# A change to a kernel

A Trainium2 kernel in raw Bass. Each change is traced through the code before it is run; then its result is given, and at the end why.

## The inputs

From the reference program:

~~~python
D_MODEL = 1024
BATCH = 1
SEQ = 512
DEPTH = 1
DEC_BATCH = 8
DEC_SEQ = 1
PAST_LEN = 512
PAGE_SIZE = 128
D_MIX = D_MODEL
H_A = 6
DK_A = 64
DV_A = 64
CHUNK_A = 64
H_B = 6
DK_B = 32
DV_B = 64
H_C = 4
DH_C = 64
DILATED_PAIRS = ((128, 1), (512, 4), (2048, 16))
QB_C = 128
QB_B = 128
N_GROUPS = 4
EXPERTS_PER_GROUP = 4
N_EXPERTS = N_GROUPS * EXPERTS_PER_GROUP
TOP_K_IN_GROUP = 2
D_FF_E = 512
PLE_DIM = 256
RMS_EPS = 1e-6
MASK_VALUE = -1e30
COL_SIZES = (H_A * DK_A, H_A * DK_A, H_A * DV_A, H_A * DV_A,
             H_B * 2 * DK_B, H_B * 2 * DK_B, H_B * DV_B,
             H_C * DH_C, H_C * DH_C, H_C * DH_C,
             H_C * DH_C, H_C * DH_C, H_C * DH_C,
             H_C * DH_C, H_C * DH_C, H_C * DH_C)
N_IN = 2 * H_A * DK_A + 2 * H_A * DV_A + 2 * H_B * 2 * DK_B + H_B * DV_B + 3 * len(DILATED_PAIRS) * H_C * DH_C
kernel_name = 'hybrid_hgrn2_diffattn_dilated_hmoe_step'
~~~

The reference program's inputs, by name, type and shape:

~~~text
x_prompt: float32 [1, 512, 1024]
x_sample: float32 [8, 1, 1024]
state_hgrn: float32 [1, 8, 6, 64, 64]
cache_k_diff: float32 [1, 40, 128, 6, 2, 32]
cache_v_diff: float32 [1, 40, 128, 6, 64]
cache_win128: float32 [1, 8, 128, 2, 4, 64]
cache_win512: float32 [1, 8, 512, 2, 4, 64]
cache_win2048: float32 [1, 8, 512, 2, 4, 64]
page_table: int32 [8, 4]
p_prompt: float32 [1, 1, 512, 256]
p_sample: float32 [1, 8, 1, 256]
norm_mix: float32 [1, 1024]
w_in: float32 [1, 1024, 4992]
hgrn_lb_logits: float32 [1, 384]
hgrn_norm: float32 [1, 64]
diff_lambda: float32 [1, 4, 32]
diff_norm: float32 [1, 64]
w_out: float32 [1, 1024, 1024]
norm_ffn: float32 [1, 1024]
router_group_w: float32 [1, 1024, 4]
router_group_b: float32 [1, 4]
router_expert_w: float32 [1, 1024, 16]
router_expert_b: float32 [1, 16]
moe_w_gate: float32 [1, 16, 1024, 512]
moe_w_up: float32 [1, 16, 1024, 512]
moe_w_down: float32 [1, 16, 512, 1024]
norm_ple: float32 [1, 1024]
ple_w_gate: float32 [1, 1024, 1024]
ple_w_proj: float32 [1, 256, 1024]
norm_final: float32 [1024]
~~~

## The kernel

This version passes the check below. Parts that the changes do not touch are left out, as marked.

~~~python
import numpy as np
import concourse.bass as bass
from concourse import mybir
from contextlib import ExitStack
F32 = mybir.dt.float32
BF16 = mybir.dt.bfloat16
I32 = mybir.dt.int32
U8 = mybir.dt.uint8
ALU = mybir.AluOpType
ACT = mybir.ActivationFunctionType
AX = mybir.AxisListType
P = 128
D = 1024
DC = D // P
SEQ = 512
NT = SEQ // P
NS = 8
NTOK = SEQ + NS
N_IN = 4992
SLAB = 384
# ... lines 21 to 26 left out
NG = 3
# ... lines 28 to 38 left out
MAXT = NE + (2 * NTOK - NE) // P
CAPW = FF * DC * 2 + D * FC
# ... lines 41 to 47 left out
LN_SPLIT = 2.0 ** -63
C_COL = 7 * SLAB
def tile_rows(i):
    return P if i < NT else NS
# ... lines 52 to 58 stand in the diff
Q_LAG, Q_EVERY = 11, 5
C_PACE = dict(dec_wt=3, dec_v=2)
KR_EARLY = 4
def projection_units():
    units = []
    for s in ORDER:
# ... lines 65 to 78 left out
        units.append(("SM", s, 0, SLAB, None))
        units[-1], units[-2] = units[-2], units[-1]
    out = []
    for n, un in enumerate(units):
        out.append(un)
        if n and units[n - 1][0] == "SM":
            out.append(("SS", units[n - 1][1], 0, SLAB, None))
    if out[-1][0] == "SM":
        out.append(("SS", out[-1][1], 0, SLAB, None))
    return out
def unit_marks(units):
    last = {sl: max(u for u in range(len(units)) if units[u][1] == sl and units[u][0] != "SS") for sl in range(NSLAB)}
# ... lines 91 to 98 left out
def schedule(units):
    last, summed = unit_marks(units)
    steps, todo = [], [(u, c, c + PART) for u, un in enumerate(units) for c in ((0,) if un[0] == "SS" else range(0, DC, PART))]
    def project_one():
        u, c0, c1 = todo.pop(0)
        steps.append(("proj", u, c0, c1))
        at = ORDER.index(units[u][1])
        if u == last[units[u][1]] and c1 == DC and at + 2 < NSLAB:
            steps.append(("slab", at + 2))
            if at < 8:
                steps.extend([("copy", 1 + x, at) for x in range(2)])
            elif at < 10:
                steps.extend([("copy", 0, 4 * (at - 8) + x) for x in range(4)])
# ... lines 112 to 114 left out
    def weave(seq, share):
        owed = 0
        for st in seq:
            steps.append(st)
            if st[0] in PE_STEPS:
# ... lines 120 to 123 left out
    steps += [("slab", 0), ("slab", 1)]
    project(max(last[1], summed[1]))
    steps.append(("samp_t",))
    project(last[1] + 2)
    steps.append(("act_fn",))
    project(last[1] + 4)
    steps.append(("log_f",))
    project(max(last[2], summed[2]))
    steps.append(("state_in",))
# ... lines 133 to 136 left out
    for i in range(NT):
        h += [("io_a", i), ("lev_mm", i, 0), ("io_b", i)]
        for l in range(1, LEVELS + 1):
# ... lines 140 to 143 left out
            if l == 3:
                h.append(("kt", i))
# ... lines 146 to 149 left out
        project_one()
    steps.append(("dst_o",))
    steps.append(("state_out",))
# ... lines 153 to 174 stand in the diff
    beside.update({("dec_v", 5 + 3 * i): ("ro", i) for i in range(NT)})
    keys, at_q = [("dec_q", b) for b in range(NS)], None
    fresh = True
    stop = len(units)
    owed = 0
    for k, st in enumerate(d):
        steps.append(st)
        owed += D_SHARE
# ... lines 183 to 185 left out
        if at_q is None and todo[0][0] > summed[11]:
            at_q = k + Q_LAG
            steps += [("q_out",), ("cached", 0, 0), ("cached", 1, 0)]
        if at_q is not None and keys and k >= at_q:
            b = keys[0][1]
            steps.append(keys.pop(0))
            steps.append(("cached", b + 2, 0) if b + 2 < NS else ("cached", b + 2 - NS, 1))
            at_q = k + Q_EVERY
        if fresh and todo[0][0] > summed[12]:
            fresh = False
            steps.append(("dec_new",))
        if st == ("d_t", nd - 2):
            steps += [("dec_q", b) for _, b in keys] + [("cached", b + 2 - NS, 1) for _, b in keys]
            keys = []
            steps.append(("dec_soft",))
    assert not fresh and todo
    def beside_units():
        kind = side.pop(0)
        steps.append(kind)
        if kind[0] == "dec_v" and kind[1] % 2 and kind[1] // 2 + 2 < NS:
            steps.append(("cached", kind[1] // 2 + 2, 1))
        if kind in beside:
            steps.append(beside.pop(kind))
        return kind[0]
    free = 0
    for k, st in enumerate(c):
# ... lines 212 to 217 stand in the diff
            if not todo:
                steps.append(("outputs",))
                free = k + 1
# ... lines 221 to 224 left out
    steps.append(("dec_out",))
    late = [("krows", u) for u in range(KR_EARLY, n_kr)]
    for i in range(NT):
        steps += [("mt", i)] + late[:1]
        late = late[1:]
        if i == 0:
            steps.append(("dec_join",))
    return steps + late + [("dec_sum",), ("ro", NT)]
def key_row_units():
    out = []
    for i in range(NT):
        out.append((i, (1, 2)))
    return out + [(i, None) for i in range(NT)] + [(NT - 1, (0,))]
def hybrid_kernel(nc, a, o):
    ctx = ExitStack()
    with ctx:
        def sb(name, shape, dt=F32):
            return ctx.enter_context(nc.sbuf_tensor(name, shape, dt))
# ... lines 243 to 247 left out
        EXPERT = sb("EXPERT", [P, 2 * CAPW])
        slab = [EXPERT[:, k * DC * SLAB:(k + 1) * DC * SLAB].rearrange("p (c n) -> p c n", c=DC) for k in range(2)]
        at0 = 2 * DC * SLAB
        cF = EXPERT[:, at0:at0 + 12 * SEQ].rearrange("p (g q t) -> p g q t", g=NG, q=4)
        at0 += 12 * SEQ
        iT = EXPERT[:, at0:at0 + NT * SLAB].rearrange("p (i n) -> p i n", i=NT)
        at0 += NT * SLAB
        gT = EXPERT[:, at0:at0 + (NT + 1) * SLAB].rearrange("p (i n) -> p i n", i=NT + 1)
        at0 += (NT + 1) * SLAB
        bvT = EXPERT[:, at0:at0 + NT * SLAB].rearrange("p (i n) -> p i n", i=NT)
        at0 += NT * SLAB
        cvT = EXPERT[:, at0:at0 + NT * NG * 256].rearrange("p (g i n) -> p g i n", g=NG, i=NT)
        at0 += NT * NG * 256
        stS = EXPERT[:, at0:at0 + NS * SLAB // 2].rearrange("p (b c v) -> p b c v", b=NS, c=3)
        at0 += NS * SLAB // 2
        kdil = [EXPERT[:, at0 + k * NG * 256:at0 + (k + 1) * NG * 256].rearrange("p (g n) -> p g n", g=NG)
                for k in range(2)]
        at0 += 2 * NG * 256
        S = EXPERT[:, at0:at0 + SLAB].rearrange("p (c n) -> p c n", c=3)
        at0 += SLAB
        blk = EXPERT[:, at0:at0 + P]
        at0 += P
        Sadd = EXPERT[:, at0:at0 + SLAB].rearrange("p (c n) -> p c n", c=3)
        at0 += SLAB
        xS = EXPERT[:, at0:at0 + DC * 32].rearrange("p (c t) -> p c t", c=DC)
        at0 += DC * 32
        assert at0 <= 2 * CAPW, at0
        xT = sb("xT", [P, DC, NTOK])
        XM = sb("XM", [P, NT + 1, D])
        samp_ = sb("samp", [P, N_IN])
        samp = samp_[0:NS, :]
        aF_ = sb("aF", [P, 9 * NTOK])
        aF = aF_[:].rearrange("p (a c t) -> p a c t", a=3, c=3)
        qF, bF, kF = aF[:, 0], aF[:, 1], aF[:, 2]
        dF_ = sb("dF", [P, 6 * SEQ])
# ... lines 283 to 289 stand in the diff
        ident = sb("ident", [P, P])
        ones = sb("ones", [P, P])
        identb = sb("identb", [P, P], BF16)
        mband = sb("mband", [P, 2 * P], BF16)
        mres = sb("mres", [P, 2 * P], BF16)
        fst = sb("fst", [P, 152])
        lmask = sb("lmask", [P, LEVELS, P], U8)
        small = sb("small", [P, 512])
        gains = sb("gains", [P, 27])
        npage = sb("npage", [1, NS * PAGES], I32)
        hg = sb("hg", [P, 64])
        dg = sb("dg", [P, 64])
        lamb = sb("lamb", [P, 4 * 32])
        ps = ctx.enter_context(nc.psum_tensor("ps", [P, 8, 512], F32))
# ... lines 304 to 314 left out
        lnb = small[:, 48:49]
        tmp = small[:, 64:128]
        one_col = small[:, 400:440]
# ... lines 318 to 324 stand in the diff
        k0 = 2 * PAGES * SLAB
        st0 = 2 * DC * SLAB + 12 * SEQ + 2 * NT * SLAB + (NT + 1) * SLAB + NT * NG * 256
        qrep = [aF_[:, k0:k0 + NQ], EXPERT[:, st0:st0 + NQ]]
        SC = aF_[:, k0 + NQ:k0 + NQ + 96].rearrange("p (g r) -> p g r", g=NG)
        SD = EXPERT[:, 2 * DC * SLAB + 12 * SEQ + 1152:2 * DC * SLAB + 12 * SEQ + 1536].rearrange("p (j r) -> p j r", j=PAGES)
        RD = aF_[0:96, k0:k0 + PAST + 1]
        RC = aF_[0:32, k0 + PAST + 1:k0 + PAST + 1 + NDIL + NG]
        rosq = aF_[:, 9 * NTOK - 2 * SLAB:9 * NTOK]
        assert k0 + PAST + 1 + NDIL + NG <= 9 * NTOK - 2 * SLAB
# ... lines 334 to 340 stand in the diff
        prodC += [EXPERT[0:96, 5 * D + k * 256:5 * D + (k + 1) * 256] for k in range(2)]
        PTf = PT[:].rearrange("p a n -> p (a n)")
        prodD = xT[:].rearrange("p c t -> p (c t)")[:, DC * NTOK - NS * SLAB:].rearrange("p (b n) -> p b n", b=NS)
        prodD_ = [prodD[:, b] for b in range(NS)]
        ds = EXPERT[:, 2 * DC * SLAB + 12 * SEQ:2 * DC * SLAB + 12 * SEQ + NT * SLAB]
# ... lines 346 to 363 left out
        names = """act_seq dve_seq pool_seq cload nload consts rstd_ok xn_ok xt_pe xt_ok gain_pe gain_ok unit_pe unit_ok outs
            tab_ok row_in row_exp samp_t_pe samp_t_ok prep_e prep_f prep_ln prep_ok
            lev_d lev_e lev_q lev_pe lev_cp io_d io_e io_ok kt_pe kt_ok h_out_pe h_out_ok h_st_pe h_st_ok
            d_s_pe d_max d_exp d_a d_t_pe d_t_ok d_o_pe d_o_ok c_s_pe c_max c_exp c_t_pe c_t_ok c_o_pe c_o_ok res_ok res_st res_ld mg_d mg_e
            kr_pe kr_ok  stload kused bq_ok q_st dec_row pv_pe pv_ok dec_pe row_ok
            ot_pe dec_done vb_pe kv_ok s_new s_o_pe s_o_ok
            ro_sq ro_e ro_ok mt_pe mt_ok woload woload_last wo_pe hres_ok n2_e u_ok u_st ut_pe ut_ok rl_pe  rt_e gexp
# ... lines 371 to 373 left out
        S_ = {n: sem(n) for n in names}
# ... lines 375 to 381 left out
        yload = [sem(f"yload{k}") for k in range(2)]
        W = [EXPERT[:, k * CAPW:(k + 1) * CAPW] for k in range(2)]
        wg_ = [w[:, 0:DC * FF].rearrange("p (c n) -> p c n", c=DC) for w in W]
# ... lines 385 to 390 stand in the diff
        wflat = wk[:].rearrange("p a n -> p (a n)")
        xg = [aflat[:, k * D:(k + 1) * D] for k in range(2)]
        xgT = [aflat[:, (2 + k) * D:(3 + k) * D].rearrange("p (c t) -> p c t", c=DC) for k in range(2)]
        hb = [dflat[:, k * FF:(k + 1) * FF] for k in range(2)]
        hT = [dflat[:, (2 + k) * FF:(3 + k) * FF].rearrange("p (c t) -> p c t", c=FC) for k in range(2)]
        yb_ = [wflat[:, k * D:(k + 1) * D] for k in range(2)]
        Ub = [wflat[:, k * D:(k + 1) * D] for k in range(3)]
        Urow = [Ub[0], Ub[1], samp_[:, N_IN - D:N_IN], Ub[2], dflat[:, 10 * P:10 * P + D]]
        RT = [aflat[:, k * D:(k + 1) * D].rearrange("p (c t) -> p c t", c=DC) for k in range(4)]
        u2d = dram("u2d", [NTOK, D])
        q_d = dram("q_d", [NS, NQ])
        Yd = dram("Yd", [MAXT * P, D])
# ... lines 403 to 421 left out
        before = take(4, 4)
# ... lines 423 to 446 left out
        assert off[0] <= N_IN, off[0]
        ple_ = EXPERT[:, 0:DC * D].rearrange("p (c n) -> p c n", c=DC)
        nfin = EXPERT[:, DC * D:(DC + 1) * D]
        q0 = CAPW
        hnT = [EXPERT[:, q0 + k * D:q0 + (k + 1) * D].rearrange("p (c t) -> p c t", c=DC) for k in range(2)]
        q0 += 2 * D
        sig = [EXPERT[:, q0 + k * D:q0 + (k + 1) * D] for k in range(2)]
# ... lines 454 to 456 left out
        for base, n_rows in ((z0, PP_EARLY), (CAPW + DC * FF, T5 - PP_EARLY)):
            plp_.append(EXPERT[:, base:base + PC * D].rearrange("p (c n) -> p c n", c=PC))
            base += PC * D
            prow += [EXPERT[:, base + k * PLE:base + (k + 1) * PLE] for k in range(n_rows)]
            base += n_rows * PLE
            pTt.append([EXPERT[:, base + k * PLE:base + (k + 1) * PLE].rearrange("p (c t) -> p c t", c=PC) for k in range(2)])
        assert base + 2 * PLE <= CAPW + 2 * DC * FF
        SEQ_P = (0, NT, 1, 2, 3)
        PG_AT = {(0, 0): 1, (0, 1): 2, (2, 0): 3, (1, 1): 4, (2, 1): 5, (3, 0): 6, (3, 1): 7, (4, 0): 8, (4, 1): 9}
        junk = wflat[:, 2 * D:3 * D]
        xflat = xT[:].rearrange("p c t -> p (c t)")
        pproj = [xflat[:, k * D:(k + 1) * D] for k in range(NT)] + [samp_[:, N_IN - D:N_IN]]
        assert off[0] <= N_IN - D
        ybuf = [[aflat[:, k * D:(k + 1) * D] for k in range(2)], [aflat[:, (2 + k) * D:(3 + k) * D] for k in range(2)]]
# ... lines 471 to 473 left out
        STEPS = schedule(UNITS)
        H_END = STEPS.index(("state_out",))
        LATER = {UNITS[st[1]][1] for st in STEPS[H_END:] if st[0] == "proj" and UNITS[st[1]][0] == "SM" and st[2] == 0}
# ... lines 477 to 486 stand in the diff
        mgw = [fst[:, 64 + 24 * k:88 + 24 * k] for k in range(2)]
        def cols(ap):
            return ap.rearrange("p (s r) -> p r s", r=4)
# ... lines 490 to 504 left out
        def _(sp):
# ... lines 506 to 514 left out
            def load_slab(at):
# ... lines 516 to 518 left out
                sp.dma_start(slab[at % 2], w[:, :, sl * SLAB:(sl + 1) * SLAB]).then_inc(slabload[at % 2], 16)
            def copy(g, b):
# ... lines 521 to 523 left out
            def state_in():
                st = a["state_hgrn"][0].rearrange("b (c e) k v -> e k b c v", e=2)
                for e in range(2):
                    for c in range(3):
                        sp.dma_start(stS[64 * e:64 * e + 64, :, c], st[e, :, :, c]).then_inc(S_["stload"], 16)
            def state_out():
                sp.wait_ge(S_["h_st_ok"], NT)
                st = o["state_hgrn_prompt"][0, 0].rearrange("(c e) k v -> e k c v", e=2)
                for e in range(2):
                    sp.dma_start(st[e], S[64 * e:64 * e + 64, :, 64 * e:64 * e + 64]).then_inc(S_["q_st"], 16)
                st = o["state_hgrn_sample"][0].rearrange("b (c e) k v -> e k b c v", e=2)
                sp.wait_ge(S_["s_new"], 1)
                for e in range(2):
                    for c in range(3):
                        sp.dma_start(st[e, :, :, c], stS[64 * e:64 * e + 64, :, c]).then_inc(S_["q_st"], 16)
            def q_out():
# ... lines 540 to 547 left out
            def cached(b, kv):
# ... lines 549 to 562 left out
                for g in range(NG):
                    r = (P, P, 32)[g]
                    src = wins[g][0, b].rearrange("(r s) k h d -> r s k (h d)", s=DIL[g])[:, 0, kv]
                    sp.dma_start(kdil[buf][0:r, g], src).then_inc(ld, 16)
                if kv == 0:
                    sp.dma_start(qrep[buf], q_d[b:b + 1, :].to_broadcast([P, NQ])).then_inc(ld, 16)
# ... lines 569 to 575 stand in the diff
                    c = C_COL + g * 768 + 256
                    out(o["win_sample"][g][0, :, WIN[g] - 1].rearrange("b k h d -> b (k h d)"), samp[:, c:c + 512])
                for i in range(NT):
                    out(o["v_diff_prompt"][0, 0, i * P:(i + 1) * P].rearrange("t h d -> t (h d)"), bvT[:, i])
                    for g in range(NG):
                        lo = i * P - (SEQ - WIN[g])
                        if lo >= 0:
# ... lines 583 to 589 stand in the diff
                    does[step](*arg)
            n_out = outs[0]
            wo = a["w_out"][0].rearrange("(c p) n -> p c n", p=P)
            sp.wait_ge(S_["c_s_pe"], NCU // 2)
            sp.wait_ge(S_["kr_pe"], KR_EARLY)
            for c in range(WO_NOW, DC):
                sp.dma_start(wout_[c], wo[:, c]).then_inc(S_["woload_last"], 16)
# ... lines 597 to 601 left out
            wsrc = dict(wg=a["moe_w_gate"][0].rearrange("e (c p) n -> p (e c) n", p=P),
                        wu=a["moe_w_up"][0].rearrange("e (c p) n -> p (e c) n", p=P),
                        wd=a["moe_w_down"][0].rearrange("e (c p) n -> p (e c) n", p=P))
            nch = dict(wg=DC, wu=DC, wd=FC)
            wdst = dict(wg=wg_, wu=wu_, wd=wd_)
# ... lines 607 to 641 left out
            sp.dma_start(nfin, a["norm_final"].rearrange("(o n) -> o n", o=1).to_broadcast([P, D])).then_inc(S_["pleload"], 16)
# ... lines 643 to 653 left out
        def _(pool):
# ... lines 655 to 712 left out
            def c_pv(n):
                kind, x, c = CU[n]
                if kind == "res" and c == 1:
                    pool.wait_ge(S_["res_ok"], x + 1)
                    pool.dma_start(res_d.rearrange("(s r) n -> r s n", r=4)[x], resid[:, x]).then_inc(S_["res_st"], 16)
                    if x == NT - 1:
                        pool.wait_ge(S_["res_st"], 16 * NT)
                        back_ = res_d.rearrange("(i p) n -> p i n", p=P)
                        pool.dma_start(XM[:, 0:NT, 2 * SLAB:D], back_[:, :, 0:256]).then_inc(S_["res_ld"], 16)
                        pool.dma_start(resn, back_[:, :, 256:CW]).then_inc(S_["res_ld"], 16)
            does = dict(krows=krows, c_pv=c_pv)
# ... lines 724 to 763 left out
        def _(act):
# ... lines 765 to 775 left out
            for i in range(NT + 1):
# ... lines 777 to 780 left out
                s.activation(rstd[0:r, i:i + 1], ssq[0:r, i:i + 1], ACT.Exp, scale=-0.5).then_inc(S_["rstd_ok"], 1)
# ... lines 782 to 790 left out
            s.activation(lb, lb, ACT.Exp).then_inc(S_["row_exp"], 1)
            act.wait_ge(S_["row_in"], 3)
            s.activation(tmp[:, 0:2], tmp[:, 0:2], ACT.Exp).then_inc(S_["row_exp"], 1)
            def proj(u, k0, k1):
# ... lines 795 to 812 left out
                else:
                    g, c = at
                    if g < 2:
                        dst = aF[:, g, c, 0:SEQ]
# ... lines 817 to 823 left out
            def samp_t():
                act.wait_ge(S_["samp_t_pe"], 1)
                s.activation(aF[:, 0:2, :, SEQ:NTOK].rearrange("p a c t -> p (a c) t"),
# ... lines 827 to 834 left out
            def log_f():
                s.preload_act_table_set("natural_log")
                for c in range(3):
                    act.wait_ge(S_["prep_f"], c + 1)
                    fb = wk[:].rearrange("p a n -> p (a n)")[:, c * NTOK:(c + 1) * NTOK]
# ... lines 840 to 846 left out
            def lev_e(j):
                act.wait_ge(S_["lev_d"], j + 1)
                B = 2 ** (j % LEVELS)
                Dv = work[:, (j % 2) * SLAB:(j % 2 + 1) * SLAB].rearrange("p (n e t) -> p n e t", e=2, t=B)
                s.activation(Dv[:, :, 1], Dv[:, :, 1], ACT.Exp)
                s.activation(Dv[:, :, 0], Dv[:, :, 0], ACT.Exp, scale=-1.0).then_inc(S_["lev_e"], 1)
            def io_a(i):
# ... lines 854 to 856 left out
                s.activation(work2[:, 768:1152].rearrange("p (c t) -> p c t", c=3), rows_of(bF, i), ACT.Exp)
                s.activation(work2[:, 1152:1536], work2[:, 1152:1536], ACT.Exp, scale=-1.0).then_inc(S_["io_e"], 1)
# ... lines 859 to 868 left out
                             ACT.Copy).then_inc(S_["h_out_ok"], 1)
            def d_s(n):
                act.wait_ge(S_["d_max"], n + 1)
# ... lines 872 to 881 stand in the diff
            def d_t(n):
                K = (n // HB + 1) * P
                act.wait_ge(S_["d_t_pe"], n + 1)
                if n >= 2:
                    act.wait_ge(S_["d_o_pe"], n - 1)
                s.activation(PT[:, n % 2, 0:K], ps[:, 6, 0:K], ACT.Copy).then_inc(S_["d_t_ok"], 1)
            def d_pv(n):
# ... lines 889 to 892 left out
            def stats(n):
                kind, x, c = CU[n]
                if kind == "res":
                    return resid[:, x, 256 + 2 * c:258 + 2 * c], resid[:, x, 260 + 2 * c:262 + 2 * c]
                return bst[:, x, 2 * c:2 * c + 2], bst[:, x, HC + 2 * c:HC + 2 * c + 2]
# ... lines 898 to 910 stand in the diff
                N = 2 * unit_keys(n) * P
                act.wait_ge(S_["c_t_pe"], n + 1)
                if n >= 2:
# ... lines 914 to 917 left out
            def c_pv(n):
                kind, x, c = CU[n]
                if kind == "res" and c == 1:
                    act.wait_ge(S_["c_o_pe"], n + 1)
                    s.activation(resid[:, x, 0:256], ps[:, 7, 0:256],
                                 ACT.Copy).then_inc(S_["res_ok"], 1)
                if kind == "band" and c == 1:
                    act.wait_ge(S_["mg_d"], x + 1)
                    g_ = mgw[x % 2]
                    s.activation(g_[:, 0:2 * HC], g_[:, 0:2 * HC], ACT.Exp).then_inc(S_["mg_e"], 1)
            def krows(u):
# ... lines 929 to 934 left out
                stage = kst[u]
                w = SLAB if groups is None else 256 * len(groups)
                s.activation(stage[:, 0:w], ps[:, u % 2, 0:w], ACT.Copy).then_inc(S_["kr_ok"], 1)
            def dec_soft():
                act.wait_ge(S_["row_ok"], 1)
                s.activation(RD, RD, ACT.Exp, bias=st96[:, 0:1], accum_out=st96[:, 1:2])
                s.activation(RC, RC, ACT.Exp, bias=st32[:, 0:1], accum_out=st32[:, 1:2]).then_inc(S_["row_exp"], 1)
# ... lines 942 to 945 left out
            def dst_v(b):
                if b == 0:
                    act.wait_ge(S_["h_st_ok"], NT)
                    act.wait_ge(S_["h_out_pe"], NT)
                    s.activation(fex, bF[:, :, SEQ:NTOK], ACT.Exp).then_inc(S_["row_exp"], 1)
            def ro(i):
# ... lines 952 to 954 left out
                s.activation(q, q, ACT.Exp, scale=-0.5).then_inc(S_["ro_e"], 1)
            def mt(i):
                r = tile_rows(i)
                act.wait_ge(S_["mt_pe"], i + 1)
                s.activation(xT[:, :, i * P:i * P + r] if i < NT else xS[:, :, 0:NS],
                             ps[:, MT_BANK[i]:MT_BANK[i] + 2, :].rearrange("p b (c t) -> p (b c) t", c=4)[:, :, 0:r],
                             ACT.Copy).then_inc(S_["mt_ok"], 1)
            does = dict(proj=proj, samp_t=samp_t, act_fn=act_fn, log_f=log_f, gate_fn=gate_fn, lev_e=lev_e, io_a=io_a, kt=kt, h_out=h_out, d_s=d_s,
                        d_t=d_t, d_pv=d_pv, c_s=c_s, c_t=c_t, c_pv=c_pv, krows=krows, dec_soft=dec_soft, dst_v=dst_v,
                        dec_out=dec_out, ro=ro, mt=mt)
            for step, *arg in STEPS:
                if step in does:
                    does[step](*arg)
            mt(NT)
            def inv_rms(i, sem_name):
# ... lines 970 to 973 left out
                s.activation(rstd[0:r, i:i + 1], ssq[0:r, i:i + 1], ACT.Exp, scale=-0.5).then_inc(S_[sem_name], 1)
# ... lines 975 to 1009 left out
            s.activation(t4, t4, ACT.Exp).then_inc(S_["gexp"], 1)
            act.wait_ge(S_["rt_e"], 2)
            s.activation(e2, e2, ACT.Exp).then_inc(S_["gexp"], 1)
# ... lines 1013 to 1052 left out
            def rms(p, ready, sem_name):
# ... lines 1054 to 1058 left out
                s.activation(rstd[0:r, i:i + 1], ssq[0:r, i:i + 1], ACT.Exp, scale=-0.5).then_inc(S_[sem_name], 1)
# ... lines 1060 to 1100 left out
        def _(dve):
# ... lines 1102 to 1132 left out
            v.tensor_copy(xS[:, :, 0:NS], xT[:, :, SEQ:NTOK]).then_inc(S_["xt_ok"], 1)
# ... lines 1134 to 1174 left out
            def act_fn():
# ... lines 1176 to 1178 left out
                v.tensor_tensor(kF, kF, f2(omlb, NTOK), ALU.mult).then_inc(S_["prep_ok"], 1)
# ... lines 1180 to 1214 left out
            def lev_q(j):
# ... lines 1216 to 1222 left out
                E = work[:, (j % 2) * SLAB:(j % 2 + 1) * SLAB].rearrange("p (c n e t) -> p c n e t", c=3, n=N, e=2)
                QK = work[:, (2 + j % 2) * SLAB:(3 + j % 2) * SLAB].rearrange("p (c n e t) -> p c n e t", c=3, n=N, e=2)
# ... lines 1225 to 1231 left out
            def lev_cp(i, l):
# ... lines 1233 to 1236 left out
                for e in range(2):
                    att = work2[:, e * SLAB:(e + 1) * SLAB].rearrange("p (c t) -> p c t", c=3)
                    src = ps[:, 2 + 2 * (k % 2) + e, 0:SLAB].rearrange("p (c t) -> p c t", c=3)
                    if l == 0:
                        last = v.tensor_tensor(att, src, ident[:].unsqueeze(1).to_broadcast([P, 3, P]), ALU.mult)
# ... lines 1242 to 1258 left out
            def h_state(i):
# ... lines 1260 to 1266 left out
                    v.tensor_tensor(S, S, Sadd, ALU.add).then_inc(S_["h_st_ok"], 1)
                else:
                    dve.wait_ge(S_["consts"], 5)
# ... lines 1270 to 1283 stand in the diff
            def weigh(n):
# ... lines 1285 to 1291 stand in the diff
                v.scalar_tensor_tensor(out=W[:, 0:K], in0=W[:, SEQ:SEQ + K], scalar=r[:, 1:2], in1=W[:, 0:K],
                                       op0=ALU.mult, op1=ALU.add).then_inc(S_["d_a"], 1)
            def c_s(n):
                kind, x, c = CU[n]
                K = unit_keys(n) * P
                dve.wait_ge(S_["c_s_pe"], n + 1)
                nm = resid[:, x, 256 + 2 * c:258 + 2 * c] if kind == "res" else bst[:, x, 2 * c:2 * c + 2]
                v.tensor_reduce(nm, ps[:, 4 - 2 * (n % 2):6 - 2 * (n % 2), 0:K], AX.X, ALU.max,
                                negate=True).then_inc(S_["c_max"], 1)
            def c_pv(n):
# ... lines 1302 to 1320 left out
                out = XM[:, x, 2 * SLAB:D]
# ... lines 1322 to 1331 left out
            def dec_new():
                dve.wait_ge(S_["unit_ok"], SUMU[12] + 1)
                seq(v.tensor_reduce(hms, ident[0:96, 0:96].rearrange("p (b r) -> p r b", b=NS), AX.X, ALU.add))
                seq(v.tensor_reduce(mB, ident[0:96, 0:96].rearrange("p (b r) -> p b r", b=NS), AX.X, ALU.add))
                seq(v.tensor_reduce(hsel, ident[0:32, 0:32].rearrange("p (b r) -> p r b", b=NS), AX.X, ALU.add))
                seq(v.tensor_reduce(mC, ident[0:32, 0:32].rearrange("p (b r) -> p b r", b=NS), AX.X, ALU.add))
# ... lines 1338 to 1346 left out
                seq(v.tensor_tensor(MD.rearrange("p (b r) -> p b r", b=NS), snd.unsqueeze(1).to_broadcast([NS, NS, 12]),
                                    f2(ident[0:NS, 0:NS], 12), ALU.mult))
                for g in range(NG):
                    last = v.tensor_tensor(MC[:, g], snc[:, g].unsqueeze(1).to_broadcast([NS, NS, HC]),
                                           f2(ident[0:NS, 0:NS], HC), ALU.mult)
# ... lines 1352 to 1481 left out
            does = dict(act_fn=act_fn, log_f=log_f, gate_fn=gate_fn, lev_d=lev_d, lev_q=lev_q, lev_cp=lev_cp, io_a=io_a, io_b=io_b, h_state=h_state,
# ... lines 1483 to 1640 left out
            def yhalf(j1, b, n_st):
# ... lines 1642 to 1644 left out
                v.tensor_copy(yb_[b][:, FF:D], ps[:, 7, :]).then_inc(S_["yb_ok"], 1)
# ... lines 1646 to 1707 left out
        def _(pe):
# ... lines 1709 to 1711 left out
            t.transpose(ps[:, 7, 0:27], work2[0:27, 0:P], ident[0:27, 0:27]).then_inc(S_["gain_pe"], 1)
# ... lines 1713 to 1751 left out
            def lev_mm(i, l):
# ... lines 1753 to 1757 left out
                else:
                    j = i * LEVELS + l - 1
                    pe.wait_ge(S_["lev_q"], j + 1)
                    L = R = work[:, (2 + j % 2) * SLAB:(3 + j % 2) * SLAB].rearrange("p (c t) -> p c t", c=3)
# ... lines 1762 to 1769 left out
            def kt(i):
# ... lines 1771 to 1773 left out
                for c in range(3):
                    last = t.transpose(ps[:, 7, c * P:(c + 1) * P], work2[:, 1152 + c * P:1152 + (c + 1) * P], ident[:])
# ... lines 1776 to 1796 left out
            def d_s(n):
                i, h = divmod(n, HB)
                K = (i + 1) * P
# ... lines 1800 to 1806 left out
                for m in range(2):
                    r = slice(64 * e + 32 * m, 64 * e + 32 * m + 32)
                    t.matmul(ps[:, 2 + 2 * (n % 2) + m, 0:K], dF[r, 0, c, i * P:(i + 1) * P], dF[r, 1, c, 0:K],
                             start=True, stop=False)
                for m in range(2):
                    last = t.matmul(ps[:, 2 + 2 * (n % 2) + m, i * P:K], identb[:], mband[:, P:2 * P],
                                    start=False, stop=True)
                last.then_inc(S_["d_s_pe"], 1)
            def d_t(n):
                i = n // HB
                pe.wait_ge(S_["d_a"], n + 1)
                if n >= 1:
                    pe.wait_ge(S_["d_t_ok"], n)
# ... lines 1820 to 1826 stand in the diff
                pe.wait_ge(S_["d_t_ok"], n + 1)
                if h == 0:
                    if i:
# ... lines 1830 to 1836 left out
            def c_s(n):
                kind, x, c = CU[n]
                K = unit_keys(n) * P
# ... lines 1840 to 1847 left out
                for g in ((1, 2) if kind == "res" else (0,)):
                    for e in range(2):
                        r = slice(64 * e, 64 * e + 64)
                        to = ps[:, 4 - 2 * (n % 2) + e, (g - 1) * P:g * P] if g else ps[:, 4 - 2 * (n % 2) + e, 0:K]
                        keys = cF[r, g, 2 + c, own] if g else cF[r, g, 2 + c, (x + 1) * P - K:(x + 1) * P]
                        t.matmul(to, cF[r, g, c, own], keys, start=(g < 2), stop=False)
                for e in range(2):
                    last = t.matmul(ps[:, 4 - 2 * (n % 2) + e, 0:K], identb[:],
                                    mres[:] if kind == "res" else mband[:, 2 * P - K:2 * P], start=False, stop=True)
                last.then_inc(S_["c_s_pe"], 1)
            def c_t(n):
# ... lines 1859 to 1861 left out
                else:
                    pe.wait_ge(S_["d_t_ok"], NT * HB)
                nk = unit_keys(n)
# ... lines 1865 to 1871 stand in the diff
                pe.wait_ge(S_["c_t_ok"], n + 1)
                if n == 0:
                    pe.wait_ge(S_["d_o_ok"], NT)
# ... lines 1875 to 1889 left out
            def krows(u):
# ... lines 1891 to 1902 left out
                for k, b in enumerate(blocks):
                    last = t.transpose(ps[:, u % 2, k * P:(k + 1) * P], b, ident[:])
                last.then_inc(S_["kr_pe"], 1)
            def dec_soft():
# ... lines 1907 to 1909 left out
                for j in range(PAGES):
                    t.transpose(ps[0:96, 2, j * P:(j + 1) * P], SD[:, j, :], ident[:])
                t.transpose(ps[0:32, 3, 0:P], SC[:, 0, :], ident[:])
                t.transpose(ps[0:32, 3, P:2 * P], SC[:, 1, :], ident[:])
                t.transpose(ps[0:32, 3, 2 * P:2 * P + 32], SC[0:32, 2, :], ident[0:32, 0:32])
# ... lines 1915 to 1919 left out
            def dec_wt():
                pe.wait_ge(S_["dec_row"], 2)
                pe.wait_ge(S_["kr_ok"], KR_EARLY)
                for j in range(PAGES):
                    t.transpose(ps[:, 0, j * 96:(j + 1) * 96], RD[:, j * P:(j + 1) * P], ident[0:96, 0:96])
                t.transpose(ps[:, 1, 0:32], RC[:, 0:P], ident[0:32, 0:32])
                t.transpose(ps[:, 1, 32:64], RC[:, P:2 * P], ident[0:32, 0:32])
                t.transpose(ps[0:32, 1, 64:96], RC[:, 2 * P:2 * P + 32], ident[0:32, 0:32])
# ... lines 1928 to 1948 left out
            def dec_v(u):
# ... lines 1950 to 1954 left out
                if win:
                    for g in range(NG):
                        r = (P, P, 32)[g]
                        last = t.matmul(ps[32 * g:32 * g + 32, 1, 0:256], ACz[0:r, g, b], kdil[b % 2][0:r, g],
# ... lines 1959 to 1979 left out
            def mt(i):
# ... lines 1981 to 1983 left out
                if i == 0:
                    pe.wait_ge(S_["c_exp"], NCU)
                    pe.wait_ge(S_["res_st"], 16 * NT)
# ... lines 1987 to 1991 left out
                for c in range(DC):
                    last = t.transpose(ps[:, b + c // 4, (c % 4) * P:(c % 4) * P + r], XM[0:r, i, c * P:(c + 1) * P],
                                       ident[0:r, 0:r])
                last.then_inc(S_["mt_pe"], 1)
            does = dict(proj=proj, samp_t=samp_t, lev_mm=lev_mm, kt=kt, h_out=h_out, h_state=h_state, d_s=d_s,
                        d_t=d_t, d_pv=d_pv, c_s=c_s, c_t=c_t, c_pv=c_pv, krows=krows, dec_soft=dec_soft,
                        dec_wt=dec_wt, dst_v=dst_v, dst_o=dst_o, dec_v=dec_v, dec_out=dec_out, dec_join=dec_join, mt=mt)
            for step, *arg in STEPS:
                if step in does:
                    does[step](*arg)
            def rows_to_columns(src, r, bank):
                for c in range(DC):
# ... lines 2004 to 2010 stand in the diff
                        last = t.matmul(ps[32 * (c % 4):32 * (c % 4) + 32, bank + hf, :], cols[:, c, 0:32],
                                        w[c][:, hf * 512:(hf + 1) * 512], start=(c < 4), stop=(c >= 4))
                last.then_inc(S_["sp_pe"], 1)
# ... lines 2014 to 2018 left out
            def wout(p, piece):
# ... lines 2020 to 2025 left out
                for c in (range(DC), range(DC // 2), range(DC // 2, DC))[piece]:
                    if p == 0 and piece == 0 and c == WO_NOW:
                        pe.wait_ge(S_["woload_last"], 16 * (DC - WO_NOW))
                    last = t.matmul(ps[:, 2 + 2 * (p % 2) + hf, :], xT[:, c, i * P:(i + 1) * P],
# ... lines 2030 to 2253 left out
~~~

## The check

Each version is built for the chip and then run in the instruction-level simulator with its race detector on. The run must end, and the outputs must be finite and agree with the reference within bounds. A version can fail by a data race, a semaphore race, a deadlock, NaN or inf, wrong values, a read of memory that it has not written, or a refusal by the build. The simulator fills memory that was never written with NaN and refuses most reads of bytes that still belong to an earlier tile.

## Change 1, to the kernel above

~~~diff
--- before.py
+++ after.py
@@ -52,7 +52,7 @@
 PART = 2
 PE_STEPS = ("lev_mm", "kt", "h_out", "h_state", "dst_v", "dst_o")
 H_SHARE = 1.6
-D_SHARE = 1.6
+D_SHARE = 1.55
 C_SHARE = 2
 NEW_FILL = 4
 ORDER = (0, 1, 2, 4, 5, 6, 7, 9, 11, 8, 10, 12, 3)
@@ -153,22 +153,22 @@
     project(last[6])
     nd = NT * HB
     d = []
-    for n in range(nd + 2):
+    for n in range(nd + 3):
         if n < nd:
             d.append(("d_s", n))
-        if 1 <= n <= nd:
-            d.append(("d_t", n - 1))
-        if n >= 2:
-            d.append(("d_pv", n - 2))
+        if 2 <= n < nd + 2:
+            d.append(("d_t", n - 2))
+        if n >= 3:
+            d.append(("d_pv", n - 3))
     c = []
     nc_ = 4 * NT
-    for n in range(nc_ + 2):
+    for n in range(nc_ + 3):
         if n < nc_:
             c.append(("c_s", n))
-        if 1 <= n <= nc_:
-            c.append(("c_t", n - 1))
-        if n >= 2:
-            c.append(("c_pv", n - 2))
+        if 2 <= n < nc_ + 2:
+            c.append(("c_t", n - 2))
+        if n >= 3:
+            c.append(("c_pv", n - 3))
     n_kr = len(key_row_units())
     side = [("krows", u) for u in range(KR_EARLY)] + [("dec_wt",)] + [("dec_v", u) for u in range(2 * NS)]
     beside = {("dec_v", 1): ("gate_fn",), ("dec_v", 3): ("gate_mul",)}
@@ -212,6 +212,8 @@
         steps.append(st)
         if k == 1:
             steps.append(("dec_norm",))
+        if st == ("c_pv", 2 * NT):
+            steps.append(("w_more",))
         if todo:
             for _ in range(min(C_SHARE, len(todo))):
                 project_one()
@@ -283,7 +285,7 @@
         dF = dF_[:].rearrange("p (a c t) -> p a c t", a=2, c=3)
         rw = sb("rw", [P, DC, 20])
         rbias = sb("rbias", [P, 20])
-        kspare = sb("kspare", [P, SEQ])
+        spart = sb("spart", [P, SLAB])
         wk = sb("wk", [P, 2, 3 * SEQ])
         work, work2 = wk[:, 0], wk[:, 1]
         PT = sb("PT", [P, 2, SEQ])
@@ -318,7 +320,10 @@
         sel4 = small[:, 184:192]
         NDIL = 2 * P + 32
         stK = work2.rearrange("p (b c v) -> p b c v", b=NS, c=3)
-        part = [kdil[0].rearrange("p g n -> p (g n)")[:, 0:SLAB], work[:, 2 * SEQ:2 * SEQ + SLAB]]
+        part = [kdil[0].rearrange("p g n -> p (g n)")[:, 0:SLAB], spart[:]]
+        wrow = wk[:].rearrange("p a n -> p (a n)")
+        dP = [wrow[:, k * 2 * SEQ:(k + 1) * 2 * SEQ] for k in range(3)]
+        cP = [wk[:, 0, 0:SEQ], wk[:, 1, 0:SEQ], wk[:, 0, SEQ:2 * SEQ]]
         kpage = [aF_[:, k * PAGES * SLAB:(k + 1) * PAGES * SLAB].rearrange("p (j n) -> p j n", j=PAGES)
                  for k in range(2)]
         NQ = SLAB + NG * 256
@@ -334,7 +339,7 @@
         ADz = EXPERT[:, st0:st0 + PAGES * NS * 32].rearrange("p (j b r) -> p j b r", j=PAGES, b=NS)
         z1 = st0 + NS * SLAB // 2 + 2 * NG * 256
         ACz = EXPERT[:, z1:z1 + NG * NS * 32].rearrange("p (g b r) -> p g b r", g=NG, b=NS)
-        kst = [wk[:, k, 2 * SEQ:3 * SEQ] for k in range(2)] + [EXPERT[:, 6 * D - SEQ:6 * D], kspare[:]]
+        kst = [wk[:, k, 2 * SEQ:3 * SEQ] for k in range(2)] + [EXPERT[:, 6 * D - SEQ:6 * D], wk[:, 1, SEQ:2 * SEQ]]
         late_ = [EXPERT[:, z1 + k * SLAB:z1 + (k + 1) * SLAB] for k in range(2)]
         kst += [late_[u % 2] for u in range(KR_EARLY, 2 * NT + 1)]
         prodC = [dF_[0:96, b * 256:(b + 1) * 256] for b in range(6)]
@@ -385,6 +390,7 @@
         wu_ = [w[:, DC * FF:2 * DC * FF].rearrange("p (c n) -> p c n", c=DC) for w in W]
         wd_ = [w[:, 2 * DC * FF:].rearrange("p (c n) -> p c n", c=FC) for w in W]
         WO_NOW = 5
+        WO_FIRST = DC * SLAB // D
         wout_ = [EXPERT[:, x * D:(x + 1) * D] for x in (0, 1, 2, 3, 4, 8, 9, 10)]
         aflat = aF_[:]
         dflat = dF_[:]
@@ -477,10 +483,8 @@
         PART0_LAST = max(SUMU[sl] for sl in range(NSLAB) if sl not in LATER)
         CU = dilated_units()
         NCU = len(CU)
-        xflat0 = xT[:].rearrange("p c t -> p (c t)")
         CW = 256 + 2 * HC
-        assert NT * CW <= DC * NTOK - NS * SLAB
-        resid = xflat0[:, 0:NT * CW].rearrange("p (r n) -> p r n", r=NT)
+        resid = EXPERT[:, DC * SLAB:DC * SLAB + NT * CW].rearrange("p (r n) -> p r n", r=NT)
         res_d = dram("res_d", [SEQ, CW])
         resn = fst[:, 0:32].rearrange("p (i n) -> p i n", i=NT)
         bst = fst[:, 32:64].rearrange("p (i n) -> p i n", i=NT)
@@ -569,7 +573,8 @@
             def outputs():
                 sp.wait_ge(S_["unit_ok"], NU)
                 wo = a["w_out"][0].rearrange("(c p) n -> p c n", p=P)
-                sp.dma_start(EXPERT[:, 0:WO_NOW * D].rearrange("p (c n) -> p c n", c=WO_NOW), wo[:, 0:WO_NOW]).then_inc(S_["woload"], 16)
+                sp.dma_start(EXPERT[:, 0:WO_FIRST * D].rearrange("p (c n) -> p c n", c=WO_FIRST),
+                             wo[:, 0:WO_FIRST]).then_inc(S_["woload"], 16)
                 out(o["k_diff_sample"].rearrange("l b t h m d -> (l b t) (h m d)"), samp[:, 5 * SLAB:6 * SLAB])
                 out(o["v_diff_sample"].rearrange("l b t h d -> (l b t) (h d)"), samp[:, 6 * SLAB:7 * SLAB])
                 for g in range(NG):
@@ -583,7 +588,12 @@
                             rows_ = (o["win_prompt"][g][0, 0, lo:lo + P, 1].rearrange("t h d -> t (h d)") if g == 0 else
                                      o["win_prompt"][g][0, 0, :, 1].rearrange("(s r) h d -> r s (h d)", r=4)[i])
                             out(rows_, cvT[:, g, i])
-            does = dict(slab=load_slab, copy=copy, state_in=state_in, state_out=state_out, q_out=q_out, cached=cached,
+            def w_more():
+                sp.wait_ge(S_["res_st"], 16 * NT)
+                wo = a["w_out"][0].rearrange("(c p) n -> p c n", p=P)
+                sp.dma_start(EXPERT[:, WO_FIRST * D:WO_NOW * D].rearrange("p (c n) -> p c n", c=WO_NOW - WO_FIRST),
+                             wo[:, WO_FIRST:WO_NOW]).then_inc(S_["woload"], 16)
+            does = dict(w_more=w_more, slab=load_slab, copy=copy, state_in=state_in, state_out=state_out, q_out=q_out, cached=cached,
                         outputs=outputs)
             for step, *arg in STEPS:
                 if step in does:
@@ -872,10 +882,10 @@
                 if n == 0:
                     act.wait_ge(S_["s_new"], 1)
                 K = (n // HB + 1) * P
-                if n >= 2:
-                    act.wait_ge(S_["d_t_pe"], n - 1)
+                if n >= 3:
+                    act.wait_ge(S_["d_t_pe"], n - 2)
                 for m in range(2):
-                    last = s.activation(wk[:, n % 2, m * SEQ:m * SEQ + K], ps[:, 2 + 2 * (n % 2) + m, 0:K], ACT.Exp,
+                    last = s.activation(dP[n % 3][:, m * SEQ:m * SEQ + K], ps[:, 2 + 2 * (n % 2) + m, 0:K], ACT.Exp,
                                         bias=negm[:, 2 * (n % 2) + m:2 * (n % 2) + m + 1],
                                         accum_out=den[:, 2 * (n % 2) + m:2 * (n % 2) + m + 1])
                 last.then_inc(S_["d_exp"], 1)
@@ -898,13 +908,13 @@
             def c_s(n):
                 K = unit_keys(n) * P
                 act.wait_ge(S_["c_max"], n + 1)
-                if n < 2:
+                if n < 3:
                     act.wait_ge(S_["d_t_pe"], NT * HB)
                 else:
-                    act.wait_ge(S_["c_t_pe"], n - 1)
+                    act.wait_ge(S_["c_t_pe"], n - 2)
                 nm, dn = stats(n)
                 for e in range(2):
-                    last = s.activation(wk[:, n % 2, e * 2 * P:e * 2 * P + K], ps[:, 4 - 2 * (n % 2) + e, 0:K], ACT.Exp,
+                    last = s.activation(cP[n % 3][:, e * 2 * P:e * 2 * P + K], ps[:, 4 - 2 * (n % 2) + e, 0:K], ACT.Exp,
                                         bias=nm[:, e:e + 1], accum_out=dn[:, e:e + 1])
                 last.then_inc(S_["c_exp"], 1)
             def c_t(n):
@@ -1270,14 +1280,14 @@
                     v.tensor_tensor(S, src, bm, ALU.mult).then_inc(S_["h_st_ok"], 1)
                 dve.wait_ge(S_["h_st_ok"], i + 1)
             def d_s(n):
-                if n:
-                    weigh(n - 1)
                 K = (n // HB + 1) * P
                 dve.wait_ge(S_["d_s_pe"], n + 1)
                 if n >= 2:
                     dve.wait_ge(S_["d_exp"], n - 1)
                 v.tensor_reduce(negm[:, 2 * (n % 2):2 * (n % 2) + 2], ps[:, 2 + 2 * (n % 2):4 + 2 * (n % 2), 0:K],
                                 AX.X, ALU.max, negate=True).then_inc(S_["d_max"], 1)
+                if n:
+                    weigh(n - 1)
             def d_t(n):
                 if n == NT * HB - 1:
                     weigh(n)
@@ -1285,7 +1295,7 @@
                 K = (n // HB + 1) * P
                 dve.wait_ge(S_["d_exp"], n + 1)
                 r = rec[:, 2 * (n % 2):2 * (n % 2) + 2]
-                W = wk[:, n % 2, :]
+                W = dP[n % 3]
                 seq(v.reciprocal(r, den[:, 2 * (n % 2):2 * (n % 2) + 2]))
                 seq(v.tensor_scalar(r[:, 1:2], r[:, 1:2], nlam, None, ALU.mult))
                 seq(v.tensor_scalar(W[:, 0:K], W[:, 0:K], r[:, 0:1], None, ALU.mult))
@@ -1820,7 +1830,7 @@
                 else:
                     pe.wait_ge(S_["s_o_ok"], 1)
                 for k in range(i + 1):
-                    last = t.transpose(ps[:, 6, k * P:(k + 1) * P], wk[:, n % 2, k * P:(k + 1) * P], ident[:])
+                    last = t.transpose(ps[:, 6, k * P:(k + 1) * P], dP[n % 3][:, k * P:(k + 1) * P], ident[:])
                 last.then_inc(S_["d_t_pe"], 1)
             def d_pv(n):
                 i, h = divmod(n, HB)
@@ -1865,7 +1875,7 @@
                 for e in range(2):
                     for k in range(nk):
                         last = t.transpose(ps[:, 6, (e * nk + k) * P:(e * nk + k + 1) * P],
-                                           wk[:, n % 2, e * 2 * P + k * P:e * 2 * P + (k + 1) * P], ident[:])
+                                           cP[n % 3][:, e * 2 * P + k * P:e * 2 * P + (k + 1) * P], ident[:])
                 last.then_inc(S_["c_t_pe"], 1)
             def c_pv(n):
                 kind, x, c = CU[n]
@@ -2004,7 +2014,7 @@
                     last = t.transpose(ps[:, bank + c // 4, (c % 4) * P:(c % 4) * P + r], src[0:r, c * P:(c + 1) * P],
                                        ident[0:r, 0:r])
                 return last
-            pe.wait_ge(S_["woload"], 16)
+            pe.wait_ge(S_["woload"], 32)
             def sample_product(cols, w, bank):
                 for hf in range(2):
                     for c in range(DC):
~~~

### Trace

1. Hunks in order.
- `D_SHARE` goes from 1.6 to 1.55.
- The d and c lists delay `d_t`/`c_t` by two units and the pv steps by three.
- A step `w_more` follows `("c_pv", 8)`.
- `kspare` [P,512] becomes `spart` [P,384], and `part[1]` moves to it.
- `dP` is three slots of 1024 over `wk`, and `cP` is three slots of 512.
- `kst[3]` moves to `wk[:, 1, 512:1024]`.
- `WO_FIRST` is 3.
- `resid` moves from xT to EXPERT[3072:4128].
- The first `woload` DMA is split in two.
- ACT waits for the exps and the PE transposes follow the three slots.
- DVE issues the max of unit n before `weigh(n-1)`.
- PE waits for `woload` 32.

2. Lists. Old and new d both hold 72 entries. `("d_t", 22)` stood at index 1+2+63+1 = 67. The new order gives 1+1+2+63 = 67 before step 24, whose first entry is d_t(22), so index 67 again. Projection owed by then falls from about 108.8 to 105.4. Can `assert not fresh and todo` fail? A smaller share only leaves more todo. Whether slab 12 is passed depends on left-out unit counts. The old `resid` in xT columns 0:1056 was written by DVE at c_s(0), in columns 256:258, so work remaining then could hardly include a read of those columns. That suggests slab 3 was already under way, and about four more parts do not reach back to slab 12 if slab 3 has several units of four parts.

3. Slots of dP. `wk` holds 3072 columns and the slots are 0:1024, 1024:2048 and 2048:3072. For n=0,1,2 nothing in D used them before. For n=3, `d_t_pe` >= 1 says the transposes of unit 0 are finished. Those waited for `d_a` 1, so the upper half read by weigh(0) is finished too. For n=23 (slot 2) the wait is 21, which is unit 20, slot 2. The counts match.

4. `den` and `negm` still have two slots. Could exp(n+1) overwrite den slot (n-1)%2 before weigh(n-1) reads it? exp(n+1) waits for `d_max` n+2. That reduce is in DVE d_s(n+1), behind weigh(n-1), whose reciprocal is inside `seq`. For negm, reduce n waits for `d_exp` n-1, so exp(n-2) has read it. Both are closed.

5. Deadlock in D. At step n PE issues d_s(n), d_t(n-2), d_pv(n-3). d_t(n-2) needs weigh(n-2), which is issued by DVE in d_s(n-1). weigh(n-1) needs exp(n-1), which needs max(n-1), already issued, and `d_t_pe` n-3, from PE step n-2. The last one, weigh(23), is in d_t(23), after weigh(22) in d_s(23). No cycle appears. PT and bank 6 keep their `d_t_ok`/`d_o_pe` waits, and the order of d_t against d_pv is unchanged.

6. New D columns of wk: 1024:1536 and 2560:3072. Who held them? `fb` in `log_f`, the level products in `work` 768:1536, the exponentials in `work2[:, 768:1152]` and the kt operand in `work2`, and `stK`. exp(0) waits for `s_new`. The sample state update follows the H work through `h_st_ok` and `h_out_pe` in `dst_v`. The old `part[1]` at 1024:1408 was a live conflict with dP[1], and the move to `spart` removes it. The size falls by 512 bytes a partition.

7. C slots: flat 0:512, 1536:2048, 512:1024. Units 0,1,2 wait for `d_t_pe` 24. Unit 3 waits for `c_t_pe` 1 and unit 15 for 13 (unit 12, slot 0). Each exp covers at most 256+256 columns, inside 512. Staging buffers are 1024:1536, 2560:3072 and 2048:2560, disjoint from cP. ACT reaches krows only after its own c_s(0), hence after all D transposes. Later reuse of 2048:2560 by `Ub[2]` needs the output DMA of u=3 finished. `kst[1]` lies in the same `Ub[2]`, so a guard for that existed, but its count is in left-out lines.

8. `resid` at 3072:4128 lies in slab[1] (3072:6144). Could projection still read it? ORDER index 11 (slab 12) uses slab[1], and index 12 (slab 3) uses slab[0]. The assert says todo has passed summed[12], which comes after slab 12's last unit, since SM is swapped one place forward and SS follows the unit behind it. So PE issued all slab[1] reads before c_s(0). The Trainium skill's TensorE page says matmuls start and complete in program order, so `c_s_pe` 1, awaited by DVE before it writes nm, covers them. ACT's copy waits for `c_o_pe`. `kst[2]` at 5632 and prodC at 5120 lie beyond 4128.

9. `w_more` writes 3072:5120. `res_st` 64 is four complete DMAs, so resid has been read. The Trainium skill's DMA page says the full increment means the transfer has landed. The ACT readers and the DVE writer of the stats precede `res_ok`. Could SP block for ever? Pool issues the fourth store at the last res c_pv; band merging needs `resn`, so res units come first, n=0..7, before c_pv(8). Any cached load that PE needs earlier stands before `w_more` in the common step list. With at most a few parts left and two projected per c step, `outputs` comes first too, and even the reverse order would not matter for the total.

10. `woload` 32: two DMAs share the semaphore, but PE waits only for the whole sum, so mixed partial counts cannot satisfy it early. The first DMA writes 0:3072, slab[0], after `unit_ok` NU. The second leaves 5120 on untouched. Together they supply chunks 0..4, and 8..10 still come from `woload_last`.

11. PSUM: score banks stay 2..5 with two slots. The max of n now runs before weigh(n-1), but exp still follows the max through `d_max`. PE's reuse wait is left out and its condition is not altered by the diff. No new bank sharing arises.

12. Weighing. The riskiest new access is `resid` on slab[1] while projection of the last slab continues. It is closed by `fresh` together with PE order and `dve.wait_ge(S_["c_s_pe"], n + 1)`. Residual risk is the reuse of `kst[3]` under `Ub[2]`, and the schedule counts that cannot be formed. The printed lines point to a pass.

Verdict before the run: it passes the check (chance of passing: 78 in 100).

### Result

The version passed the check.

## Why change 1 passed

A near version failed with a data race:

~~~text
RaceCondition: Single-core race (core 0)
WRITE(xT) without proper synchronization with prior op READ(xT) which is PE instruction #1077, but this WRITE is only synchronized with PE instructions through #1066.
Prior Instruction I-5416 :  PE Matmult wait:S[unit_ok]>=69 out=[dt.float32@ps_set:[[4096, 128], [1, 384]]] in=[dt.float32@EXPERT_set:[[24576, 128], [1, 384]], dt.float32@xT_set+256:[[4160, 128], [1, 128]]] start_tensor_calc=True stop_tensor_calc=False tile_size=(128, 128) tile_position=(0, 0) 
[cut]
~~~

From that version to this one:

~~~diff
--- before.py
+++ after.py
@@ -213,4 +213,6 @@
         if k == 1:
             steps.append(("dec_norm",))
+        if st == ("c_pv", 2 * NT):
+            steps.append(("w_more",))
         if todo:
             for _ in range(min(C_SHARE, len(todo))):
@@ -389,4 +391,5 @@
         wd_ = [w[:, 2 * DC * FF:].rearrange("p (c n) -> p c n", c=FC) for w in W]
         WO_NOW = 5
+        WO_FIRST = DC * SLAB // D
         wout_ = [EXPERT[:, x * D:(x + 1) * D] for x in (0, 1, 2, 3, 4, 8, 9, 10)]
         aflat = aF_[:]
@@ -481,8 +484,6 @@
         CU = dilated_units()
         NCU = len(CU)
-        xflat0 = xT[:].rearrange("p c t -> p (c t)")
         CW = 256 + 2 * HC
-        assert NT * CW <= DC * NTOK - NS * SLAB
-        resid = xflat0[:, 0:NT * CW].rearrange("p (r n) -> p r n", r=NT)
+        resid = EXPERT[:, DC * SLAB:DC * SLAB + NT * CW].rearrange("p (r n) -> p r n", r=NT)
         res_d = dram("res_d", [SEQ, CW])
         resn = fst[:, 0:32].rearrange("p (i n) -> p i n", i=NT)
@@ -573,5 +574,6 @@
                 sp.wait_ge(S_["unit_ok"], NU)
                 wo = a["w_out"][0].rearrange("(c p) n -> p c n", p=P)
-                sp.dma_start(EXPERT[:, 0:WO_NOW * D].rearrange("p (c n) -> p c n", c=WO_NOW), wo[:, 0:WO_NOW]).then_inc(S_["woload"], 16)
+                sp.dma_start(EXPERT[:, 0:WO_FIRST * D].rearrange("p (c n) -> p c n", c=WO_FIRST),
+                             wo[:, 0:WO_FIRST]).then_inc(S_["woload"], 16)
                 out(o["k_diff_sample"].rearrange("l b t h m d -> (l b t) (h m d)"), samp[:, 5 * SLAB:6 * SLAB])
                 out(o["v_diff_sample"].rearrange("l b t h d -> (l b t) (h d)"), samp[:, 6 * SLAB:7 * SLAB])
@@ -587,5 +589,10 @@
                                      o["win_prompt"][g][0, 0, :, 1].rearrange("(s r) h d -> r s (h d)", r=4)[i])
                             out(rows_, cvT[:, g, i])
-            does = dict(slab=load_slab, copy=copy, state_in=state_in, state_out=state_out, q_out=q_out, cached=cached,
+            def w_more():
+                sp.wait_ge(S_["res_st"], 16 * NT)
+                wo = a["w_out"][0].rearrange("(c p) n -> p c n", p=P)
+                sp.dma_start(EXPERT[:, WO_FIRST * D:WO_NOW * D].rearrange("p (c n) -> p c n", c=WO_NOW - WO_FIRST),
+                             wo[:, WO_FIRST:WO_NOW]).then_inc(S_["woload"], 16)
+            does = dict(w_more=w_more, slab=load_slab, copy=copy, state_in=state_in, state_out=state_out, q_out=q_out, cached=cached,
                         outputs=outputs)
             for step, *arg in STEPS:
@@ -2008,5 +2015,5 @@
                                        ident[0:r, 0:r])
                 return last
-            pe.wait_ge(S_["woload"], 16)
+            pe.wait_ge(S_["woload"], 32)
             def sample_product(cols, w, bank):
                 for hf in range(2):
~~~

In the near version `resid` lay in xT columns 0:1056. The message shows a projection matmul, PE #1077, reading `xT_set+256` with 128 columns, while the xT write is ordered with PE only through #1066. The weights come from EXPERT offset 0, `slab[0]`, which holds the last slab, 3. So a slab 3 unit was only starting after C had begun. The writer is not named; likely it is the DVE max or an ACT write into `resid`, since `resid[:, 0, 256:258]` starts at column 256.

The change moves `resid` to `EXPERT[:, DC * SLAB:...]`, columns 3072:4128, the area of `slab[1]`. Its last user is slab 12. `assert not fresh and todo` holds only once todo has passed `summed[12]`, so those matmuls precede every `c_s` on PE. The TensorE page says matmuls complete in program order, and DVE waits `c_s_pe` before its first write there. The unfinished slab 3 reads `slab[0]` and xT, which `resid` no longer shares.

The new place was also a target of the early w_out load. That load now stops at 3*1024 = 3072, and `w_more` fills 3072:5120 after `res_st` 64; the DMA page takes the full increment as completion. PE waits for `woload` 32, the sum of both DMAs. The rule on ordering comes from the message and the code.

On a chip. No chip run of this version is shown, and a pass in the simulator leaves that open.

The trace in hindsight. The forecast was right. Step 8 decided it, with steps 9 and 10 for the load. Step 10 is false in "8..10 still come from `woload_last`" as chunks: the loop gives chunks 5, 6 and 7, placed at EXPERT blocks 8, 9 and 10. Step 9's "at most a few parts left" was a guess: the near run shows a slab 3 unit only starting after C began, so at least DC/PART = 4 parts remained there. Its conclusion about the sum stands without it. Step 2 reasoned from the old placement and did not say that staying in xT would race. The result settles the assert, the reuse of `kst[3]` and the unit order for the simulator. Steps 2, 7, 9 and 11 rested partly on left-out lines.

To carry over. When a schedule change lets projection run past the start of the next phase, check every buffer that phase writes against the operands the remaining matmuls still read, and check any load aimed at its new place.
